# A change to a kernel

A Trainium2 kernel in Tile. Each change is traced through the code before it is run; then its result is given, and at the end why.

## The inputs

From the reference program:

~~~python
D_MODEL = 1024
BATCH = 1
SEQ = 256
DEPTH = 2
GRID_W = 64
CTX_LEN = 256
HEAD_DIM = 64
ATTN_HEADS = 8
KV_HEADS = 2
Q_PER_KV = ATTN_HEADS // KV_HEADS
ATTN_WIDTH = ATTN_HEADS * HEAD_DIM
KV_WIDTH = KV_HEADS * HEAD_DIM
WINDOW = 128
BLOCK = 128
FOURIER_GROUPS = 4
FOURIER_GROUP_DIM = 64
FOURIER_WIDTH = FOURIER_GROUPS * FOURIER_GROUP_DIM
CONV_GROUPS = 4
CONV_WIDTH = 256
CONV_TAPS = 3
MIX_WIDTH = ATTN_WIDTH + FOURIER_WIDTH + CONV_WIDTH
PROJ_SIZES = (ATTN_WIDTH, KV_WIDTH, KV_WIDTH, ATTN_WIDTH,
              FOURIER_WIDTH, FOURIER_WIDTH,
              CONV_WIDTH, CONV_WIDTH, CONV_WIDTH, CONV_WIDTH)
PROJ_WIDTH = 2 * ATTN_WIDTH + 2 * KV_WIDTH + 2 * FOURIER_WIDTH + 4 * CONV_WIDTH
ROPE_FREQS = HEAD_DIM // 4
ROPE_BASE = 10000.0
NORM_EPS = 1e-6
N_EVEN = (DEPTH + 1) // 2
N_ODD = DEPTH // 2
N_MOD = 9
D_FF = 2816
EPS = 1e-6
DA_HEADS = 4
DA_HD = 64
DA_VD = 2 * DA_HD
ML_HEADS = 4
ML_QK = 64
ML_V = 128
ML_CONV = 3
GLA_HEADS = 4
GLA_K = 128
CHUNK = 64
def setup_inputs(seed=0):
    out = dict(first_inputs(seed))
    for name, value in second_inputs(seed + 1).items():
        if name != "x":
            out[name + "_2"] = value
    return out
def setup_inputs(seed=0):
    import zlib
    import numpy as np
    out = dict(_drawn_inputs(seed))
    spreads = {}
    factors = {'b_mod': 3.092,
     'sink': 21.561,
     'conv_b': 8.0,
     'mlstm_conv_b_2': 3.831,
     'mlstm_norm_g_2': 3.322}
    for name, (base, spread) in spreads.items():
        noise = np.random.default_rng([zlib.crc32(name.encode()), seed]).standard_normal(out[name].shape)
        drawn = base * np.exp(spread * noise) if base else spread * noise
        out[name] = jnp.asarray(drawn.astype(out[name].dtype))
    for name, factor in factors.items():
        out[name] = (out[name] * factor).astype(out[name].dtype)
    return out
~~~

## The kernel

This version passes the check below. Parts that the changes do not touch are left out, as marked.

~~~python
from contextlib import ExitStack
import numpy as np
import concourse.bass as bass
import concourse.tile as tile
from concourse import mybir
F32 = mybir.dt.float32
F32R = mybir.dt.float32r
AF = mybir.ActivationFunctionType
ALU = mybir.AluOpType
AX = mybir.AxisListType
PSUM = bass.MemoryType.PSUM
P = 128
D = 1024
KT = 8
N = 256
T = 512
XS = slice(0, 256)
CS = slice(256, 512)
# ... lines 19 to 42 left out
C2A = 0
# ... lines 44 to 55 left out
HB = 1
MS = 4
def constants():
# ... lines 59 to 82 left out
    for g in range(2):
        s = slice(g * 64, g * 64 + 64)
# ... lines 85 to 115 left out
class Kern:
    def __init__(self, tc, I, C, out, dbg=None):
        self.tc, self.nc, self.I, self.C, self.out, self.dbg = tc, tc.nc, I, C, out, dbg
        self.bgq = []
        self.todo = []
    def bg(self, n=1):
        while n > 0 and self.bgq:
            try:
                next(self.bgq[0])
                n -= 1
            except StopIteration:
                self.bgq.pop(0)
    def drain_until(self, gen):
        while any(g is gen for g in self.bgq):
            self.bg()
# ... lines 131 to 171 left out
    def mm3(self, ps, wh, wl, xh, xl, start, stop):
        mm = self.nc.tensor.matmul
        mm(ps, wh, xh, start=start, stop=False)
        mm(ps, wh, xl, start=False, stop=False)
        mm(ps, wl, xh, start=False, stop=stop)
    def row(self, mms, after=None):
        for args, kw in mms:
            if after is None:
                after = self.nc.tensor.matmul(*args, **kw)
            else:
                with self.tc.issue_after(after.ins):
                    after = self.nc.tensor.matmul(*args, **kw)
        return after
    def acc(self):
        return self.pacc.tile([P, T], F32, name="acc", tag="acc")
    def sc(self):
        return self.psc.tile([P, T], F32, name="sc", tag="sc")
    def facc(self):
        self.nacc += 1
        return self.acc() if self.nacc % 5 in (0, 2, 4) else self.sc()
    def wk(self):
        return self.pw.tile([P, T], F32, name="wk", tag="wk")
    def proj(self, chunk, cols, xs, segs, evict=None, korder=False, alloc=None, hook=None, order=None):
# ... lines 195 to 197 left out
        sl = slice(segs[0].start, segs[-1].stop)
        pss = []
        def one(ps, cf, n, k):
            self.mm3(ps[:, sl], cf(hi, k), cf(lo, k), xs[k][0][:, sl], xs[k][1][:, sl], n == 0, n == len(order) - 1)
        if korder:
            pss = [alloc() for _ in cols]
            for n, k in enumerate(order):
                for ps, cf in zip(pss, cols):
                    one(ps, cf, n, k)
        for i, cf in enumerate(cols):
            if not korder:
                pss.append(alloc())
                for n, k in enumerate(order):
                    one(pss[i], cf, n, k)
            if evict is not None:
                evict(i, pss[i])
            if hook is not None:
                hook()
        return pss
    def proj_first(self, tiles, xs, segs):
        pss = [self.facc() for _ in tiles]
        both = list(zip(pss, tiles))
        for s in segs:
            parts = [both] if s is not segs[-1] else [[t for t in both if t[1][0] is ch]
                                                      for ch in dict((id(t[0]), t[0]) for t in tiles).values()]
            for part in parts:
                for k in range(KT):
                    for ps, (ch, cf, _) in part:
                        self.mm3(ps[:, s], cf(ch[0], k), cf(ch[1], k), xs[k][0][:, s], xs[k][1][:, s], k == 0, k == KT - 1)
        for ps, (_, _, ev) in zip(pss, tiles):
            ev(ps)
    def hook(self):
        for g in list(self.todo):
            for _ in range(g[1]):
# ... lines 232 to 242 left out
    def mods_dve(self, w, ncols, cs, dst, bias, vecs=(0, 1)):
# ... lines 244 to 259 left out
        ps = self.wk()
        nv = len(vecs)
        po = ps[:, :nv * nft].rearrange("p (v f) -> p v f", v=nv)
        Rv = R[:, 0:nv].rearrange("p v (f j) -> p j v f", j=4)
        for j in range(4):
            nc.tensor.matmul(po, self.sel[:, j * P:(j + 1) * P], Rv[:, j], start=(j == 0), stop=(j == 3))
        for v in vecs:
            nc.vector.tensor_tensor(dst[:, v], po[:, v], bias, ALU.add)
        yield
    def mods_pe(self, w, ncols, dst, bias, vec, pin=0):
        nc = self.nc
        c0 = 0
        while c0 < ncols:
# ... lines 273 to 287 left out
            row = self.p1.tile([P, 512], F32, name="mrow", tag="mrow", bufs=2)[:, 0:cw]
            nc.scalar.copy(row, ps[:, 0:cw])
            ps2 = self.wk()
            for q in range(nq):
                nc.tensor.transpose(ps2[:, q * P:(q + 1) * P], row[:, q * P:(q + 1) * P], self.ident)
            f = slice(c0 // P, (c0 + 4 * cw) // P)
# ... lines 294 to 318 left out
    class Stat:
# ... lines 320 to 334 left out
        def columns(self, pin=False):
            K, nc = self.K, self.K.nc
            ps = K.wk()
# ... lines 338 to 347 left out
        def finish(self, alloc=None, pin=False):
# ... lines 349 to 351 left out
            ps2 = (alloc or K.wk)()
# ... lines 353 to 408 left out
    def setup(self):
        nc, I, C, cp = self.nc, self.I, self.C, self.cp
        segs = {}
        T0, T1, T2 = [self.p1.tile([P, P], F32, name="vr", tag="vr", bufs=3) for _ in range(3)]
# ... lines 413 to 424 left out
        rows(T0, 0, [("c", one(I["c"][0])), ("cc", one(I["c_ctx"]))], nc.sync)
# ... lines 426 to 431 left out
        rows(T0, 0, [("c2", one(I["c_2"][0])), ("cc2", one(I["c_ctx_2"]))], nc.scalar, 32)
        nc.scalar.activation(T0[32:48, :], T0[32:48, :], AF.Silu)
        rows(T0, 0, [("bmod", two(I["b_mod"])), ("gpre", two(I["g_pre"])), ("gpost", two(I["g_post"]))], nc.scalar, 48)
        s1 = [("adab0", one(I["ada_b_2"][0])), ("normg", three(I["norm_g_2"])), ("fing", one(I["final_g_2"]))]
        s2 = [("adab1", one(I["ada_b_2"][1])), ("mcw", three(I["mlstm_conv_w_2"])), ("mcb", two(I["mlstm_conv_b_2"])),
                            ("dng", two(I["diff_norm_g_2"])), ("mng", I["mlstm_norm_g_2"][0]), ("gng", two(I["gla_norm_g_2"])),
                            ("gbg", three(I["gla_b_gate_2"])), ("convw", three(I["conv_w"])), ("convb", two(I["conv_b"]))]
        def columns(i, Tt, a, b):
            ps = self.wk()
# ... lines 441 to 443 left out
        self.late = [lambda: (columns(0, T0, 32, 64), columns(0, T0, 64, P)),
                     lambda: (rows(T1, 128, s1, RQ(nc)), rows(T2, 256, s2, RQ(nc))),
# ... lines 446 to 448 left out
        self.C2 = cp.tile([P, KT, N], F32, name="C2")
        self.xn = [(self.xnp.tile([P, T], F32R, name=f"xh{k}"), self.xnp.tile([P, T], F32R, name=f"xl{k}"))
                   for k in range(KT)]
        self.m1 = [cp.tile([P, 2, 24], F32, name=f"m1_{l}") for l in range(2)]
        self.m2 = [cp.tile([P, 2, 72], F32, name=f"m2_{l}") for l in range(2)]
    def set_cst(self, base):
        nc = self.nc
        t = self.p1.tile([P, KT, 32], F32, name=f"cst{base}")
        nc.gpsimd.memset(t, 0.0)
        for v in range(2):
            nc.vector.tensor_copy(t[:, :, v], self.vec[:, base + v * 8:base + v * 8 + 8])
        return t
    def load_T(self, src, dst, stat, load=None, act=0):
        nc = self.nc
        raw = load([P, KT, 256]) if load else self.wraw.tile([P, KT, 256], F32, name="wr", tag="wr")
        xt = raw.rearrange("p (t a) c -> p t (a c)", t=2)
        nc.sync.dma_start(xt, src.rearrange("(t p) c -> p t c", p=P))
        for tt in range(2):
            for g in range(2):
                ps = self.wk()
                for j in range(4):
                    nc.tensor.transpose(ps[:, j * P:(j + 1) * P], xt[:, tt, (g * 4 + j) * P:(g * 4 + j + 1) * P], self.ident)
                o = dst[:, g * 4:(g + 1) * 4, tt * P:(tt + 1) * P]
                (nc.scalar.copy if 2 * tt + g < act else nc.vector.tensor_copy)(o, ps.rearrange("p (j n) -> p j n", j=4))
            yield
        for k in range(KT):
            stat.add(dst[:, k])
        yield
    def first_block(self):
        nc, I, tc = self.nc, self.I, self.tc
        V = self.vseg
        st = [self.Stat(self), self.Stat(self)]
        self.rope_tables(self.cp)
        with self.rawpool(RI):
            for _ in self.load_T(I["x"][0], self.X, st[0], self.wload):
                pass
            for i, _ in enumerate(self.mods_pe(I["w_mod"][0, :, 0:2048], 2048, self.m1[0][:, :, 0:16], V["bmod"][:, 0:16],
                                               self.cst, PM)):
                if i == 0:
                    self.late[0]()
                elif i == 3:
                    rbx = st[0].finish(alloc=self.sc)
                elif i == RL:
                    self.late[1]()
        st[0] = rbx
        bga = self.mods_pe(I["w_mod"][0, :, 2048:3072], 1024, self.m1[0][:, :, 16:24], V["bmod"][:, 16:24], self.cst)
        bgb = self.mods_pe(I["w_mod"][1], 3072, self.m1[1], V["bmod"][:, 24:48], self.cst)
        def ada():
            cst = self.set_cst(32)
# ... lines 498 to 506 stand in the diff
        m = self.m1[l]
        A = self.sm.tile([P, 2, KT], F32, name="A1", tag="A", bufs=2)
        self.scaleA(A, m[:, :, 8:16], self.vseg["gpre"][:, l * 8:(l + 1) * 8])
        return A, m[:, :, 0:8]
    def fb_layer(self, l, stats, bga, bgb, AB):
        nc, I, tc = self.nc, self.I, self.tc
        V = self.vseg
        upd = l == 0
        m = self.m1[l]
        A, B = AB
        xn = self.xn
        w = I["w_in"][l]
        if l == 0:
            first = [self.wcols(w, 512)]
            with tc.high_priority(offset=HP):
                self.apply_norm(0, stats[0], A, B)
        qsegs = list(SEGS) if upd else [XS]
        TW = T if upd else N
        nseg = len(qsegs)
        fb = self.fb
        f1 = lambda nm, w_=T, bufs=1: fb.tile([P, w_], F32, name=nm, tag=nm, bufs=bufs)
        four = f1("four", 10 * P)
        nc.scalar.dma_start(four, self.C["four"])
        band = f1("band", 2 * P)
        nc.scalar.dma_start(band, self.C["band"])
        wf = fb.tile([P, 2, P], F32, name="wf")
        nc.gpsimd.memset(wf, 0.0)
        for g in range(4):
            o = (g % 2) * 64
            nc.scalar.dma_start(wf[o:o + 64, g // 2, o:o + 64], I["w_fourier"][l, g])
        sk = fb.tile([P, 2, 8], F32, name="sk")
        nc.scalar.dma_start(sk[:, 0], I["sink"][l:l + 1, :].to_broadcast([P, 8]))
        nc.vector.tensor_scalar(sk[:, 1], sk[:, 0], -1.0, None, ALU.mult)
        rtmp = lambda: fb.tile([P, 2, T], F32, name="E", tag="E", bufs=EB).rearrange("p a (b n) -> p (a b) n", n=N)
        rows = [slice(0, 64), slice(64, 128)]
        fr = lambda nm, w_=T: fb.tile([P, w_], F32R, name=nm, tag=nm)
        kh, klo = [fr("kh0"), fr("kh1")], fr("klo")
        vtok = fb.tile([P, 4, P], F32, name="vtok")
        c01 = [self.col(0), self.col(1)]
        def ev_kv(i, ps):
            if i == 0:
                self.rope(ps, ps[:, XS], rtmp())
                for j in range(2):
                    r = rows[j]
                    nc.scalar.copy(kh[j][r], ps[r])
                    nc.vector.tensor_tensor(klo[r], ps[r], kh[j][r].bitcast(F32), ALU.subtract)
                    nc.scalar.copy(kh[j][rows[1 - j]], ps[r])
            else:
                vT = fb.tile([P, T], F32, name="vT", tag="E", bufs=EB)
                nc.scalar.copy(vT, ps)
                p2 = self.wk()
# ... lines 558 to 565 left out
        def ev_q(i, ps, c=0):
# ... lines 567 to 573 left out
        def softmax(pss, width, E, t):
            sm = fb.tile([P, 4, 2], F32, name="sft", tag="sft", bufs=3)
            for hh, ps in enumerate(pss):
# ... lines 577 to 579 left out
            for hh, ps in enumerate(pss):
# ... lines 581 to 586 left out
                if hh < SA:
                    nc.scalar.activation(E[:, hh, 0:width], E[:, hh, 0:width], AF.Copy, scale=sm[:, 2, hh:hh + 1])
                else:
                    nc.vector.tensor_scalar(E[:, hh, 0:width], E[:, hh, 0:width], sm[:, 2, hh:hh + 1], None, ALU.mult)
        def scores(t, si, i):
            seg = qsegs[si]
            nk = 4 if si == 0 else 2
            ks = slice(0, T) if si == 0 else CS
            E = fb.tile([P, 2, T], F32, name="E", tag="E", bufs=EB)
            pss = [self.sc()[:, 0:nk * P] for _ in range(2)]
            q = [qs[t][hh][:, seg.start + i * P:seg.start + (i + 1) * P] for hh in range(2)]
            full = [((pss[hh], q[hh], kh[hh][:, ks]), dict(start=True, stop=False)) for hh in (1, 0)]
            half = [((pss[hh], q[hh][rows[hh]], klo[rows[hh], ks]), dict(start=False, stop=True)) for hh in (0, 1)]
            self.row(full + half)
            if si == 0:
                b = slice((1 - i) * P, (2 - i) * P)
                for ps in pss:
                    nc.vector.tensor_tensor(ps[:, b], ps[:, b], band[:, i * P:(i + 1) * P], ALU.add)
            softmax(pss, nk * P, E, t)
            return E
        def values(t, si, i, E, pso):
            seg = qsegs[si]
            nk = 4 if si == 0 else 2
            wd = nk * P
            PT = fb.tile([P, 2, 4, P], F32, name="PT", tag="PT", bufs=2)
            for hh in range(2):
                p2 = self.wk()
                for j in range(nk):
                    nc.tensor.transpose(p2[:, j * P:(j + 1) * P], E[:, hh, j * P:(j + 1) * P], self.ident)
                (nc.scalar.copy if hh == 0 else nc.vector.tensor_copy)(
                    PT[:, hh, 0:nk], p2[:, 0:wd].rearrange("p (j n) -> p j n", j=nk))
            o = slice(seg.start + i * P, seg.start + (i + 1) * P)
            self.row([((pso[r, o], vtok[:, j if si == 0 else j + 2, r], PT[:, hh, j]), dict(start=(j == 0), stop=(j == nk - 1)))
                      for j in range(nk) for hh, r in ((1, rows[1]), (0, rows[0]))])
            if i == 1 and si == nseg - 1:
                att[t] = f1(f"qs{t}0", TW)
                nc.scalar.copy(att[t], pso[:, 0:TW])
        def attend():
            last = None
            for t in range(4):
                pso = None
                for si in range(nseg):
                    for i in range(2):
                        E = scores(t, si, i)
                        if last is not None:
                            values(*last)
                        if pso is None:
                            pso = self.wk()
                        last = (t, si, i, E, pso)
                        yield
# ... lines 637 to 645 stand in the diff
        gt = lambda t: fb.tile([P, 2, N + 2], F32, name=f"ga{t}", tag=f"ga{t}")
        tcv = [gt(t) for t in range(2)]
        wide = slice(0, TW)
        def simple(dst):
            def ev(i, ps):
                (nc.scalar.copy if i == 0 else nc.vector.tensor_copy)(dst[i], ps[:, wide])
            return ev
        ff = uf
        def fourier():
            for si, seg in enumerate(qsegs):
                U = fb.tile([P, 2, 2, 2 * P], F32, name="U", tag="PT", bufs=2)
                for tt in range(2):
                    ps = self.wk()
                    for ft in range(2):
                        nc.tensor.matmul(ps[:, ft * 256:(ft + 1) * 256],
                                         uf[ft][:, seg.start + tt * P:seg.start + (tt + 1) * P],
                                         four[:, 0:256], start=True, stop=True)
                    nc.scalar.copy(U[:, tt].rearrange("p a b -> p (a b)"), ps)
                for ft in range(2):
                    ps = self.wk()
                    n = 0
                    for tt in range(2):
                        for cs in range(2):
                            nc.tensor.matmul(ps[:, 0:N], U[:, tt, ft, cs * P:(cs + 1) * P],
                                             four[:, (2 + 4 * cs + 2 * tt) * P:(4 + 4 * cs + 2 * tt) * P],
                                             start=(n == 0), stop=(n == 3))
                            n += 1
                    F = self.sm.tile([P, N], F32, name="nu", tag="nu", bufs=3)
                    nc.vector.tensor_copy(F, ps[:, 0:N])
                    p2 = self.wk()
                    nc.tensor.matmul(p2[:, 0:N], wf[:, ft, :], F, start=True, stop=True)
                    nc.scalar.copy(ff[ft][:, seg], p2[:, 0:N])
        def ev_cc(i, ps):
            for s in range(2):
                nc.gpsimd.memset(tcv[i][:, s, 0:1], 0.0)
                nc.gpsimd.memset(tcv[i][:, s, N + 1:N + 2], 0.0)
            nc.vector.tensor_tensor(tcv[i][:, 0:nseg, 1:N + 1], ps[:, wide].rearrange("p (s n) -> p s n", n=N),
                                    zc[i].rearrange("p (s n) -> p s n", n=N), ALU.mult)
        def conv():
            cw, cb = V["convw"], V["convb"]
            for i in range(2):
                y3 = zc[i].rearrange("p (s n) -> p s n", n=N)
                t3 = tcv[i][:, 0:nseg]
                wc = lambda tap: cw[:, l * 6 + tap * 2 + i:l * 6 + tap * 2 + i + 1]
                nc.vector.tensor_scalar(y3, t3[:, :, 0:N], wc(0), cb[:, l * 2 + i:l * 2 + i + 1], ALU.mult, ALU.add)
                nc.vector.scalar_tensor_tensor(y3, t3[:, :, 1:N + 1], wc(1), y3, ALU.mult, ALU.add)
                nc.vector.scalar_tensor_tensor(y3, t3[:, :, 2:N + 2], wc(2), y3, ALU.mult, ALU.add)
                nc.vector.tensor_tensor(zc[i], zc[i], bc[i], ALU.mult)
        if l == 0:
            for _ in self.load_T(I["ctx"][0], self.C1, stats[1], self.wload, CA):
                pass
            first.append(headchunk(0, 0))
            pss = [[self.facc() for _ in c01] for _ in first]
            for v, seg in enumerate(SEGS):
                if v == 1:
                    self.norm_seg(1, stats[1], A, B, PX)
                for j, ch in enumerate(first):
                    for i, cf in enumerate(c01):
                        for k in range(KT):
                            self.mm3(pss[j][i][:, seg], cf(ch[0], k), cf(ch[1], k), xn[k][0][:, seg], xn[k][1][:, seg],
                                     k == 0, k == KT - 1)
                        if v == 1:
                            (ev_q if j else ev_kv)(i, pss[j][i])
            self.late[2]()
            q_proj(1, hook=hook)
        else:
            bgs = lambda n: (lambda: self.bg(n))
# ... lines 713 to 740 left out
        def gate(k0, lst, gates):
            for i, (a, g) in enumerate(zip(lst, gates)):
                tc.keep_in_program_order(nc.scalar.activation(g, g, AF.Silu))
                for seg in qsegs:
                    nc.vector.tensor_tensor(g[:, seg], a[:, seg], g[:, seg], ALU.mult)
                merged.append((k0 + i, g))
        self.proj(headchunk(768, 0), c01, xn, qsegs, simple(ga[0:2]), hook=hook)
        for _ in att_gen:
            pass
        self.drain_until(bgb)
        self.nextAB = self.fb_AB(1) if l == 0 else self.normAB(0, 0)
        if l == 1:
            self.res[1] = self.C2
# ... lines 754 to 756 left out
        gate(4, ff, gf)
        gate(6, zc, gc)
        gate(0, [att[0], att[1]], ga[0:2])
        self.proj(headchunk(768, 1), c01, xn, qsegs, simple(ga[2:4]))
        gate(2, [att[2], att[3]], ga[2:4])
        wo = I["w_out"][l]
# ... lines 763 to 765 left out
        if l == 1:
            self.apply_norm(1, self.c2stat.finish(), *self.nextAB)
        order = [4, 5, 6, 7, 0, 1, 2, 3]
        ys = [fb.tile([P, 2, T], F32, name="E", tag="E", bufs=EB) for _ in range(3)]
        ys.append(fb.tile([P, 4, N], F32, name="PT", tag="PT", bufs=2).rearrange("p (a b) n -> p a (b n)", a=2))
        y = [ys[k // 2][:, k % 2, 0:TW] for k in range(KT)]
        pst = [self.Stat(self) for _ in qsegs]
        post = []
        def wo_chunk(c):
            cs_ = slice(c * 256, (c + 1) * 256)
# ... lines 776 to 779 left out
        for v, seg in enumerate(qsegs):
# ... lines 781 to 798 left out
            post.append(fin())
# ... lines 800 to 802 left out
    def second_block(self):
        nc, I, tc = self.nc, self.I, self.tc
        V = self.vseg
        cs2 = self.vec[:, 32:48]
        ada = I["ada_w_2"]
        mk = lambda l, a, b, vecs=(0, 1): self.mods_dve(ada[l, :, a * D:b * D], (b - a) * D, cs2,
                                                         self.m2[l][:, :, a * 8:b * 8], V[f"adab{l}"][:, a * 8:b * 8], vecs)
        self.res[1] = self.C2
        with self.modpool():
            g = mk(0, 3, 9)
            self.bgq.append(g)
# ... lines 814 to 820 left out
        with self.modpool():
            g = mk(1, 0, 3)
            self.bgq.append(g)
# ... lines 824 to 827 left out
        with self.modpool():
            g1 = mk(1, 3, 5)
            g = mk(1, 5, 9, (0,))
            self.bgq += [g1, g]
# ... lines 832 to 839 left out
        with tc.tile_pool(name="fin", bufs=1, reuse_waits="tile") as fp:
            pss = {}
            for k in range(KT):
                t = self.sm.tile([P, N], F32, name="nu", tag="nu", bufs=3)
                nc.scalar.activation(t, self.X[:, k], AF.Copy, scale=V["fing"][:, k:k + 1])
                for tt in range(2):
                    if k % 4 == 0:
                        pss[tt, k // 4] = self.facc()
                    nc.tensor.transpose(pss[tt, k // 4][:, (k % 4) * P:(k % 4 + 1) * P], t[:, tt * P:(tt + 1) * P], self.ident)
            y = stats[0].columns()
            for g in range(2):
                for tt in range(2):
                    o = fp.tile([P, 512], F32, name="osb", tag="osb", bufs=4)
                    if tt:
                        nc.vector.tensor_scalar(o, pss[tt, g], y[:, tt:tt + 1], None, ALU.mult)
                    else:
                        nc.scalar.activation(o, pss[tt, g], AF.Copy, scale=y[:, tt:tt + 1])
# ... lines 857 to 876 left out
    def ffn(self, l, which, segs, stats, ni, cfirst=0):
        nc, I, tc = self.nc, self.I, self.tc
# ... lines 879 to 890 left out
        wi, wo = I["ffn_w_in_2"][l, which], I["ffn_w_out_2"][l, which]
        out = [self.Stat(self) for _ in segs]
        with self.rawpool(RF), tc.tile_pool(name="ff", bufs=1, reuse_waits="tile") as ff:
# ... lines 894 to 906 left out
            def pairs(g, sg, korder=False):
                ca = self.wcols(wi, g * 256)
                cb = self.wcols(wi, 2816 + g * 256)
                sl = slice(sg[0].start, sg[-1].stop)
                if korder:
                    ps = [self.facc() for _ in range(4)]
# ... lines 913 to 926 left out
                if g >= SK[ni // 2 + 2 * l]:
                    self.bg(BP[ni // 2 + 2 * l])
            def outs(k0, k1, last):
                for v, sg in enumerate([[s] for s in segs] if last else [segs]):
                    for _, c, ch in self.twice(v, lambda c: self.wcols(wo, c * 256, 256, k0, k1 - k0), W3):
# ... lines 932 to 940 left out
                        if not last:
                            self.bg(BO[ni // 2 + 2 * l])
# ... lines 943 to 958 left out
    def tokproj(self, chunk, xn, tts, evict):
        mm = self.nc.tensor.matmul
        hi, lo = chunk
        for a in range(0, len(tts), 2):
            ps = self.acc()
            for b, tt in enumerate(tts[a:a + 2]):
                o = ps[:, b * 256:(b + 1) * 256]
                s = slice(tt * P, (tt + 1) * P)
                for k in range(KT):
                    mm(o, xn[k][0][:, s], hi[:, k, :], start=(k == 0), stop=False)
                    mm(o, xn[k][0][:, s], lo[:, k, :], start=False, stop=False)
                    mm(o, xn[k][1][:, s], hi[:, k, :], start=False, stop=(k == KT - 1))
            evict(tts[a], ps)
    def padchunk(self, w, groups):
# ... lines 973 to 975 left out
        c0 = min(c for _, c, _ in groups)
        n = sum(n for _, _, n in groups)
# ... lines 978 to 985 left out
    def rope(self, ps, dst, tmp=None):
# ... lines 987 to 1006 left out
    def gated_out(self, w, G, segs, order, xs=None, hook=None, ready=None):
        nc = self.nc
        out = [self.Stat(self) for _ in segs]
# ... lines 1010 to 1021 left out
    def even_mixer(self, stats):
        nc, I, tc = self.nc, self.I, self.tc
        V = self.vseg
# ... lines 1025 to 1028 left out
        w = I["even_w_in_2"][0]
        c01 = [self.col(0), self.col(1)]
        mm = nc.tensor.matmul
        hook = self.hook
        with tc.tile_pool(name="ev", bufs=1, reuse_waits="tile") as ev:
# ... lines 1034 to 1039 left out
            for i in range(4):
                nc.gpsimd.dma_start(gb[32 * i:32 * i + 4, :], I["mlstm_gate_b_2"][0, i:i + 1, :].rearrange("a b -> b a"))
            dl = ev.tile([1, 4, 64], F32, name="dl")
            nc.gpsimd.dma_start(dl, I["diff_lambda_2"])
# ... lines 1044 to 1065 left out
            def ev_g(_, ps):
                nc.vector.tensor_scalar(R1, ps, gb, None, ALU.add)
            self.proj(gch, [lambda wt, k: wt[:, k, :]], xn, SEGS, ev_g)
            I_, F_ = slice(0, 36), slice(64, 100)
# ... lines 1070 to 1073 left out
            def lam_gate_rows():
# ... lines 1075 to 1086 left out
                for dr in range(2):
                    r = slice(64 + 32 * dr, 68 + 32 * dr)
# ... lines 1089 to 1094 left out
                for dr in range(2):
                    r = slice(32 * dr, 32 * dr + 4)
# ... lines 1097 to 1113 left out
                psl = self.wk()
                mm(psl[:, 0:1], self.ones[0:1, :], lam[:, 3:4], start=True, stop=True)
                nc.vector.tensor_scalar(nlam, psl[:, 0:1], -1.0, None, ALU.mult)
                ps = self.wk()
# ... lines 1118 to 1134 left out
            def mlstm():
                for hh in range(4):
                    r = slice(64 * (hh % 2), 64 * (hh % 2) + 64)
                    q, kk = mq[r, hh // 2], mq[r, 2 + hh // 2]
                    Es = []
                    for dr in range(2):
                        row = dr * 32 + hh
                        pm = self.wk()
                        mm(pm, self.ident[:, row:row + 1].to_broadcast([P, P]), R3, start=True, stop=True)
# ... lines 1144 to 1147 left out
                        ex = lambda o, i_, c_: nc.scalar.activation(o, i_, AF.Exp, bias=gcol[:, c_, row:row + 1])
# ... lines 1149 to 1160 left out
                        Es.append(E)
# ... lines 1162 to 1165 left out
                    for i in range(3):
                        S = self.sc()
                        if i == 0:
                            mm(S, kb(2), q, start=True, stop=True)
                        elif i == 1:
                            mm(S[:, 0:256], kb(3), q[:, CS], start=True, stop=True)
                            mm(S[:, 256:512], kb(3), q[:, XS], start=True, stop=True)
                        else:
                            for b, (kt_, qt_) in enumerate(((0, 1), (0, 0), (1, 1), (1, 0))):
                                mm(S[:, b * P:(b + 1) * P], kb(kt_), qb(qt_), start=True, stop=True)
                        for dr in range(2):
                            a, b = rng[dr][i]
                            o = Es[dr][:, i, a:b]
                            nc.vector.scalar_tensor_tensor(o, S[:, a:b], 0.125, o, ALU.mult, ALU.mult)
# ... lines 1180 to 1184 left out
                    for tt in range(4):
                        po = self.wk()
                        for dr in range(2):
                            L = blk[dr][tt]
                            for n_, (kt_, sl_, b_) in enumerate(L):
                                mm(po[:, dr * 130:dr * 130 + 130], Es[dr][:, sl_, b_ * P:(b_ + 1) * P], V1[:, kt_, hh],
                                   start=(n_ == 0), stop=(n_ == len(L) - 1))
                        pv = po[:, 0:260].rearrange("p (d f) -> p d f", d=2)
# ... lines 1193 to 1226 left out
            def dattn(units):
                for h, sis in units:
                    c0, hc = h // 2, h % 2
                    for si in sis:
                        nk = 4 if si == 0 else 2
                        wd = nk * P
                        for i in range(2):
# ... lines 1234 to 1236 left out
                            for c in range(2):
                                r = slice(64 * c, 64 * c + 64)
                                ps = self.sc()
                                mm(ps[:, 0:wd], dq[c0][r, hc, tt * P:(tt + 1) * P],
# ... lines 1241 to 1249 left out
                            p2 = self.wk()
                            for j in range(nk):
                                nc.tensor.transpose(p2[:, j * P:(j + 1) * P], E[:, 0, j * P:(j + 1) * P], self.ident)
                            PT = ev.tile([P, 4, P], F32, name="PT", tag="PT", bufs=2)
                            (nc.scalar.copy if i else nc.vector.tensor_copy)(PT[:, 0:nk], p2[:, 0:wd].rearrange("p (j n) -> p j n", j=nk))
                            po = self.wk()
                            for j in range(nk):
                                jj = j if si == 0 else j + 2
                                mm(po[:, 0:P], PT[:, j], dv[c0][:, jj, hc * P:(hc + 1) * P], start=(j == 0), stop=(j == nk - 1))
                            nc.scalar.copy(ot[:, tt, h * P:(h + 1) * P], po[:, 0:P])
                            jk = self.sm.tile([P, P], F32, name="dg", tag="dg", bufs=3)
                            nc.scalar.activation(jk, po[:, 0:P], AF.Square, accum_out=oss[:, tt, h:h + 1])
                            yield
            self.todo.append((mlstm(), MS))
# ... lines 1264 to 1266 left out
            self.todo.append((dattn([(0, (0, 1)), (1, (0, 1))]), 1))
# ... lines 1268 to 1274 left out
            def merge_d(si):
# ... lines 1276 to 1280 left out
                for hh in range(4):
                    ps = self.wk()
# ... lines 1283 to 1287 left out
            def merge_m(si):
                s = SEGS[si]
                for hh in range(4):
                    ps = self.wk()
# ... lines 1292 to 1295 left out
            def tail():
                yield from dattn([(2, (0,)), (3, (0,))])
                for _ in range(ID):
# ... lines 1299 to 1303 left out
            self.todo.append((tail(), TS))
# ... lines 1305 to 1312 left out
            return self.gated_out(I["even_w_out_2"][0], self.m2[0][:, :, 40:48], SEGS, EO, hook=hook, ready=self.finish_todo)
    def odd_mixer(self, stats):
        nc, I, tc = self.nc, self.I, self.tc
        V = self.vseg
# ... lines 1317 to 1319 left out
        w = I["odd_w_in_2"][0]
        c01 = [self.col(0), self.col(1)]
        mm = nc.tensor.matmul
        with self.rawpool(RO), tc.tile_pool(name="od", bufs=1, reuse_waits="tile") as od:
# ... lines 1324 to 1329 left out
            for d in range(2):
                nc.gpsimd.dma_start(wg[16 * d:16 * d + 16, d, :], I["gla_w_gate_2"][0, d])
            lrT = od.tile([P, T], F32, name="lrT")
            vt = od.tile([P, 4, D], F32, name="vt")
# ... lines 1334 to 1336 left out
            kT, qT, gs, kds, ats = {}, {}, {}, {}, {}
            def p_k(c, korder=False):
                def ev(i, ps):
                    kT[2 * c + i] = b2("kT", T, 3)
                    (nc.vector.tensor_copy if i else nc.scalar.copy)(kT[2 * c + i], ps)
                self.proj(self.wcols(w, 512 + 256 * c), c01, xn, SEGS, ev, korder=korder, hook=hook)
            at = [-1000]
            def p_q(c, korder=False):
                def ev(i, ps):
                    qT[2 * c + i] = b2("qT", N, 4)
                    (nc.vector.tensor_copy if i else nc.scalar.copy)(qT[2 * c + i], ps[:, XS])
                self.proj(self.wcols(w, 256 * c), c01, xn, [XS], ev, korder=korder, hook=hook)
            def p_v(c):
                def ev(tt, ps):
                    nc.scalar.copy(vt[:, tt:tt + 2, c * 256:(c + 1) * 256], ps.rearrange("p (t f) -> p t f", t=2))
# ... lines 1352 to 1363 left out
            def gates(h):
                ps, z, lb = [], [], []
                zl[h] = z, lb
                for d in range(2):
                    ps.append(self.wk())
                    mm(ps[d], wg[:, d, h * P:(h + 1) * P], lrT, start=True, stop=True)
                for d in range(2):
                    bcol = V["gbg"][:, d * 4 + h:d * 4 + h + 1]
                    z.append(b2("z", T))
                    lb.append(b2("lb", T))
# ... lines 1374 to 1377 left out
            def decays(h):
# ... lines 1379 to 1384 left out
                for d in range(2):
# ... lines 1386 to 1389 left out
                    sc = b2("scx")
                    if d == 0:
                        nc.gpsimd.memset(sc[:, N - 1:N], 0.0)
                        nc.vector.tensor_tensor_scan(sc[:, 0:N - 1][:, ::-1], one.to_broadcast([P, N - 1]), z[d][:, N + 1:T][:, ::-1],
                                                     0.0, ALU.mult, ALU.add)
                    else:
                        nc.gpsimd.memset(sc[:, 0:1], 0.0)
                        nc.vector.tensor_tensor_scan(sc[:, 1:N], one.to_broadcast([P, N - 1]), z[d][:, N:T - 1], 0.0, ALU.mult, ALU.add)
# ... lines 1398 to 1404 left out
                    for o, i_, sg in ((ebl, b3[:, :, e], s16), (qe, bc, s16), (ke, bc, -s16), (t, t, s16), (sc, sc, s16)):
                        ins = nc.scalar.activation(o, i_, AF.Exp, scale=sg)
                        if PIN and not acts:
                            tc.keep_in_program_order(ins)
                        acts.append(ins)
                    gs[h, d] = (qe, ke, t, sc, ebl)
                for d in range(2):
                    qe, ke, kd, kc, ebl = gs[h, d]
                    nc.vector.scalar_tensor_tensor(qe, qT[h], float(128 ** -0.5), qe, ALU.mult, ALU.mult)
                    nc.vector.tensor_tensor(ke, kT[h][:, XS], ke, ALU.mult)
                    nc.vector.tensor_tensor(kd, kT[h][:, XS], kd, ALU.mult)
                    nc.vector.tensor_tensor(kc, kT[h][:, CS], kc, ALU.mult)
            def turn(h):
                for d in range(2):
                    qe, ke, kd, kc, ebl = gs[h, d]
                    ps = self.wk()
                    for i in range(2):
                        nc.tensor.transpose(ps[:, i * P:(i + 1) * P], kd[:, i * P:(i + 1) * P], self.ident)
                        nc.tensor.transpose(ps[:, (2 + i) * P:(3 + i) * P], kc[:, i * P:(i + 1) * P], self.ident)
                    kdt = od.tile([P, 4, P], F32, name="kdt", tag="kdt", bufs=8)
                    nc.scalar.copy(kdt.rearrange("p a b -> p (a b)"), ps)
                    kds[h, d] = kdt
            def intra(h):
                at = od.tile([P, 2, P], F32, name="atile", tag="atile", bufs=4)
                nc.gpsimd.memset(at, 0.0)
                ps = self.wk()
                for d in range(2):
                    qe, ke = gs[h, d][0], gs[h, d][1]
                    for i in range(2):
                        s = slice(i * P, (i + 1) * P)
                        mm(ps[:, (2 * d + i) * P:(2 * d + i + 1) * P], ke[:, s], qe[:, s], start=True, stop=True)
                pv = ps.rearrange("p (d i n) -> p d i n", d=2, i=2)
                for hf in range(2):
                    r = slice(64 * hf, 64 * hf + 64)
                    o = at[r, :, r]
                    m_ = lambda d: glm[r, None, d, :].to_broadcast([64, 2, 64])
                    nc.vector.tensor_tensor(o, pv[r, 0, :, r], m_(0), ALU.mult)
                    tb = od.tile([P, 2, 64], F32, name="tb", tag="tb", bufs=2)
                    nc.vector.tensor_tensor(tb[r], pv[r, 1, :, r], m_(1), ALU.mult)
                    nc.vector.tensor_tensor(o, o, tb[r], ALU.add)
                ats[h] = at
            S, po, osbs = {}, {}, {}
            vh = lambda h: slice(h * 256, (h + 1) * 256)
            def begin(h, alloc):
                for d in range(2):
                    ps = self.wk()
                    for j in range(2):
                        mm(ps[:, 0:256], kds[h, d][:, 2 + j], vt[:, 2 + j, vh(h)], start=(j == 0), stop=(j == 1))
                    S[h, d] = od.tile([P, 256], F32, name="S", tag="S", bufs=6)
                    nc.scalar.copy(S[h, d], ps[:, 0:256])
                b = alloc()
                po[h] = [b[:, 0:256], b[:, 256:512]]
# ... lines 1457 to 1471 stand in the diff
                osb = osbs[h] = od.tile([P, 2, 256], F32, name="osb", tag="osb", bufs=1)
                for i in range(2):
                    jk = self.sm.tile([P, N], F32, name="sq", tag="sq", bufs=3)
                    nc.scalar.activation(jk, po[h][i], AF.Square, accum_out=ss[:, i:i + 1])
                y = self.rsqrt_cols(ss, 2, 1.0 / 256.0)
                for i in range(2):
                    nc.vector.tensor_scalar(osb[:, i], po[h][i], y[:, i:i + 1], None, ALU.mult)
            hx = [(hi[:, CS], lo[:, CS]) for hi, lo in xn]
            def gate(h):
                ps = self.wk()
                for j in range(2):
                    for i in range(2):
                        nc.tensor.transpose(ps[:, (2 * j + i) * P:(2 * j + i + 1) * P], osbs[h][:, i, j * P:(j + 1) * P], self.ident)
                for j in range(2):
                    k = 2 * h + j
                    nc.vector.scalar_tensor_tensor(rr[:, k], ps[:, j * 256:(j + 1) * 256], V["gng"][:, j:j + 1], rr[:, k],
                                                   ALU.mult, ALU.mult)
# ... lines 1489 to 1519 stand in the diff
            p_v(2)
# ... lines 1521 to 1527 stand in the diff
        for tt in range(2):
            o = fp.tile([P, D], F32, name="osb", tag="osb", bufs=2)
            for g in range(2):
                ps = self.wk()
                for j in range(4):
                    k = g * 4 + j
                    s_ = self.X[:, k, tt * P:(tt + 1) * P] if src is None else src[k][:, tt * P:(tt + 1) * P]
                    nc.tensor.transpose(ps[:, j * P:(j + 1) * P], s_, self.ident)
                (nc.scalar.copy if g else nc.vector.tensor_copy)(o[:, g * 512:(g + 1) * 512], ps)
            nc.sync.dma_start(self.out[0, tt * P:(tt + 1) * P, :], o)
_INS = ['x', 'c', 'ctx', 'c_ctx', 'w_mod', 'b_mod', 'g_pre', 'g_post', 'w_in', 'w_out', 'sink', 'w_fourier', 'conv_w', 'conv_b',
        'c_2', 'ctx_2', 'c_ctx_2', 'ada_w_2', 'ada_b_2', 'norm_g_2', 'ffn_w_in_2', 'ffn_w_out_2', 'even_w_in_2', 'even_w_out_2',
        'diff_lambda_2', 'diff_norm_g_2', 'mlstm_conv_w_2', 'mlstm_conv_b_2', 'mlstm_gate_b_2', 'mlstm_norm_g_2', 'odd_w_in_2',
        'odd_w_out_2', 'gla_w_gate_2', 'gla_b_gate_2', 'gla_norm_g_2', 'final_g_2']
_OUTS = [((1, 256, 1024), 'float32')]
def kernel(**inputs):
    import numpy as _np
    import concourse.bacc as _bacc
    import concourse.tile as _tile
    from concourse import mybir as _mybir
    from concourse.bass_utils import run_bass_kernel_spmd as _run
    nc = _bacc.Bacc("TRN2", target_bir_lowering=False, num_devices=1)
    arrays, aps, cst = {}, {}, {}
    for name in _INS:
        a = _np.ascontiguousarray(inputs[name])
        arrays[f"in_{name}_dram"] = a
        aps[name] = nc.dram_tensor(f"in_{name}_dram", a.shape, _mybir.dt.from_np(a.dtype), kind="ExternalInput").ap()
    for name, a in constants().items():
        a = _np.ascontiguousarray(a)
        arrays[f"const_{name}_dram"] = a
        cst[name] = nc.dram_tensor(f"const_{name}_dram", a.shape, _mybir.dt.from_np(a.dtype), kind="ExternalInput").ap()
    shape, dtype = _OUTS[0]
    out = nc.dram_tensor("out_0_dram", shape, _mybir.dt.from_np(_np.dtype(dtype)), kind="ExternalOutput").ap()
    with _tile.TileContext(nc) as tc:
        Kern(tc, aps, cst, out).run()
    r = _run(nc, [arrays], core_ids=[0])
    return r.results[0]["out_0_dram"]
~~~

## The check

Each version is built for the chip and then run in the instruction-level simulator with its race detector on. The run must end, and the outputs must be finite and agree with the reference within bounds. A version can fail by a data race, a semaphore race, a deadlock, NaN or inf, wrong values, a read of memory that it has not written, or a refusal by the build. The simulator fills memory that was never written with NaN and refuses most reads of bytes that still belong to an earlier tile. Tile gives a tile its slot at its first write; tiles of one tag take their slots in the order in which the code first writes them, while other ready work may be reordered; a deadlock over slots is found when the kernel is built.

## Change 1, to the kernel above

~~~diff
--- before.py
+++ after.py
@@ -498,9 +498,10 @@
             yield from self.mods_pe(I["ada_w_2"][0, :, 0:3072], 3072, self.m2[0][:, :, 0:24], V["adab0"][:, 0:24], cst)
         bgc = ada()
         self.c2stat = self.Stat(self)
-        self.bgq = [bga, bgb, self.load_T(I["ctx_2"][0], self.C2, self.c2stat, act=C2A), bgc]
+        self.bgq = [bga, bgb, self.load_T(I["ctx_2"][0], self.C2, self.c2stat, act=C2A)]
         with self.rawpool(RB), tc.tile_pool(name="fb", bufs=1, reuse_waits="tile") as self.fb:
             self.fb_layer(0, st, bga, bgb, self.fb_AB(0))
+            self.bgq.append(bgc)
             if self.dbg != "fb0":
                 self.fb_layer(1, self.nstat, None, bgc, self.nextAB)
     def fb_AB(self, l):
@@ -637,9 +638,11 @@
             values(*last)
             yield
         att_gen = attend()
+        early = [6 if l == 0 else 0]
         def hook():
             next(att_gen, None)
-            self.bg(HB)
+            self.bg(HB + (early[0] > 0))
+            early[0] -= 1
         gf = [f1(f"gf{t}", TW) for t in range(2)]
         uf = [f1(f"uf{t}", TW) for t in range(2)]
         zc = [f1(f"zc{t}", TW) for t in range(2)]
@@ -1457,15 +1460,18 @@
                 for i in range(2):
                     mm(po[h][i], ats[h][:, i], vt[:, i, vh(h)], start=(i == 0), stop=False)
             def advance(h, step):
+                at_ = []
                 for d in range(2):
                     c = 3 - step if d else step
-                    i, r = c // 2, slice(64 * (c % 2), 64 * (c % 2) + 64)
-                    mm(po[h][i][r], gs[h, d][0][:, c * 64:(c + 1) * 64], S[h, d], start=False, stop=(step == 3))
-                    if step < 3:
-                        ps = self.wk()
-                        mm(ps[:, 0:256], kds[h, d][r, i], vt[r, i, vh(h)], start=True, stop=True)
+                    at_.append((d, c, c // 2, slice(64 * (c % 2), 64 * (c % 2) + 64)))
+                pss = [self.wk()[:, 0:256] for _ in range(2)] if step < 3 else []
+                self.row([((po[h][i][r], gs[h, d][0][:, c * 64:(c + 1) * 64], S[h, d]), dict(start=False, stop=(step == 3)))
+                          for d, c, i, r in at_[::-1]])
+                if step < 3:
+                    self.row([((pss[d], kds[h, d][r, i], vt[r, i, vh(h)]), dict(start=True, stop=True)) for d, c, i, r in at_])
+                    for d, c, i, r in at_:
                         s2 = od.tile([P, 256], F32, name="S", tag="S", bufs=6)
-                        nc.vector.scalar_tensor_tensor(s2, S[h, d], gs[h, d][4][:, c:c + 1], ps[:, 0:256], ALU.mult, ALU.add)
+                        nc.vector.scalar_tensor_tensor(s2, S[h, d], gs[h, d][4][:, c:c + 1], pss[d], ALU.mult, ALU.add)
                         S[h, d] = s2
             def norm(h):
                 ss = od.tile([P, 2], F32, name="gss", tag="gss", bufs=2)
@@ -1489,31 +1495,34 @@
                     self.hilo(hx[k], XS, rr[:, k])
             plan.update({
                 0: [(gates, 0)],
-                1: [(decays, 0)],
-                2: [(turn, 0), (gates, 1)],
-                3: [(intra, 0), (decays, 1)],
-                4: [(turn, 1), (gates, 2)],
-                5: [(begin, 0, self.sc), (intra, 1), (decays, 2)],
-                6: [(advance, 0, 0), (turn, 2), (begin, 1, self.sc), (gates, 3)],
-                7: [(advance, 0, 1), (advance, 1, 0), (intra, 2), (decays, 3)],
-                8: [(advance, 0, 2), (advance, 1, 1), (turn, 3)],
-                9: [(advance, 0, 3), (advance, 1, 2), (intra, 3)],
-                10: [(norm, 0), (advance, 1, 3)],
-                11: [(gate, 0), (norm, 1), (begin, 2, self.sc)],
-                12: [(advance, 2, 0), (begin, 3, self.sc)],
-                13: [(advance, 2, 1), (advance, 3, 0), (gate, 1)],
-                14: [(advance, 2, 2), (advance, 3, 1)],
-                15: [(advance, 2, 3), (advance, 3, 2)],
-                16: [(norm, 2), (advance, 3, 3)],
-                17: [(gate, 2), (norm, 3)],
+                2: [(decays, 0)],
+                3: [(gates, 1)],
+                4: [(turn, 0)],
+                5: [(intra, 0), (decays, 1)],
+                6: [(gates, 2)],
+                7: [(turn, 1), (begin, 0, self.sc)],
+                8: [(advance, 0, 0), (intra, 1), (decays, 2)],
+                9: [(advance, 0, 1), (begin, 1, self.sc), (gates, 3)],
+                10: [(advance, 0, 2), (advance, 1, 0), (turn, 2)],
+                11: [(advance, 0, 3), (advance, 1, 1), (intra, 2), (decays, 3)],
+                12: [(norm, 0), (advance, 1, 2)],
+                13: [(advance, 1, 3), (turn, 3), (begin, 2, self.sc)],
+                14: [(advance, 2, 0), (intra, 3)],
+                15: [(gate, 0), (advance, 2, 1)],
+                16: [(norm, 1), (advance, 2, 2), (begin, 3, self.sc)],
+                17: [(gate, 1), (advance, 2, 3), (advance, 3, 0)],
+                18: [(norm, 2), (advance, 3, 1)],
+                19: [(gate, 2), (advance, 3, 2)],
+                20: [(advance, 3, 3), (norm, 3)],
+                21: [(gate, 3)],
             })
             p_q(0, True)
-            p_q(1)
             self.norm_seg(1, stats[1], A, B, PO)
-            p_k(0, True)
             self.proj(self.padchunk(w, [(0, 3072, 32)]), [lambda wt, k: wt[:, k, :]], xn, SEGS,
                       lambda i, ps: nc.scalar.copy(lrT, ps))
             at[0] = 0
+            p_q(1)
+            p_k(0, True)
             p_v(0)
             p_k(1)
             p_v(1)
@@ -1521,7 +1530,6 @@
             p_v(3)
             for h in range(4):
                 p_r(h)
-            gate(3)
             return self.gated_out(I["odd_w_out_2"][0], self.m2[1][:, :, 40:48], [XS], list(range(KT)), hx)
     def store_T(self, fp, src=None):
         nc = self.nc
~~~

### Trace

1. The hunks, in order.
- `first_block`: `bgc` leaves the initial `bgq` and is appended between the two `fb_layer` calls.
- `fb_layer`'s `hook`: the first six calls of layer 0 pull two background units instead of one.
- `advance`: the two `po` matmuls go through `self.row`, d=1 first. The two state matmuls write two `wk` tiles held together. Tag `S` (6 slots) is written after both.
- `plan`: 22 keys, 0 to 21, instead of 18; `gate(3)` moves in at 21.
- `p_q(1)` and `p_k(0, True)` move after the `lrT` projection and after `at[0] = 0`.
- The explicit `gate(3)` is removed.

2. `bgc`: is it complete before its results are used? Layer 1 receives it as its `bgb` parameter, and `self.drain_until(bgb)` pulls until that generator has left the queue. It is in the queue by then, since the append precedes the call. `bg` serves only the head, so the `ctx_2` `load_T` ahead of it finishes too. Only then do `self.normAB(0, 0)` and `self.res[1] = self.C2` run. Layer 0 drains its own `bgb`, with `bga` ahead of it. `ada()` is lazy: `set_cst(32)` runs at its first pull, after layer 0, inside the same `rawpool(RB)`; `self.vec` and `adab0` are filled by the late loads, so later is no worse. Closed.

3. `hook`: `early` starts at 6 in layer 0. Calls 1 to 6 give `HB + 1 = 2` and call 7 gives 1. In layer 1 it starts at 0 and goes negative, giving 1. An empty queue stops `bg` through `while n > 0 and self.bgq`. Can two successive pulls strand a slot? The second pull follows the first in program order, in the same generator or the next. Generator order is unchanged. The `mods_pe` lines that hold tiles over a yield are left out.

4. `advance`, step 0 by hand. d=0: c=0, i=0, r=0:64. d=1: c=3, i=1, r=64:128. Step 1: c=1 (i=0, r=64:128) and c=2 (i=1, r=0:64). Step 3: c=3 and c=0. The parities always differ, and so does `i`, so the two `po` writes fall in different quadrants and different column halves of the bank. Both contract over 128 partitions, so they are not different row tiles. Does swapping them alter sums? Each adds to its own region with `start=False`, after `begin` wrote every row of both halves. The swap is harmless.

5. State matmuls: operands `kds[h, d][r, i]` and `vt[r, i, vh(h)]` cover 64 partitions, with opposite r for the two d, so they are two different row tiles. Could they collide in one bank? The Trainium skill's PSUM page warns that different row tiles must not write one bank concurrently. Here `pss` holds two separate `wk()` tiles of [128, 512] fp32, 2 KiB each, hence two banks. The `scalar_tensor_tensor` has one PSUM input (`pss[d]`), SBUF `S` and an SBUF scalar, all from partition 0: legal. The pair d/`pss[d]` matches.

6. Two `wk` at once: `gates` also writes two `wk` tiles before consuming either. First-write order is `pss[0]`, `pss[1]`, the same as the chain in `row`, and no other `wk` is taken between. No circular wait.

7. Tag `S`, 6 slots. With heads 0 and 1 active at step 10: four live, plus two `s2` gives six. The old `S` pair is released by its matmul and its update. `begin(2)` at 13 follows `advance(1, 3)`, `begin(3)` at 16 follows `advance(2, 2)`. At most six live. It fits exactly.

8. Hook count. The code before reaches key 17 through `p_v` x4, `p_k(1)` and `p_r` x4; its trailing `gate(3)` needs `osbs[3]` from `norm(3)` at key 17, so those gave at least 18 calls. `p_q(1)` and `p_k(0)` add two each through `proj`'s per-column `hook()`, giving 22. Key 21 is reached. The body of the odd hook is left out; two calls per projection makes 18 exactly. Assignment: `p_q(1)` 0-1, `p_k(0)` 2-3, `p_v(0)` 4-5, `p_k(1)` 6-7, `p_v(1)` 8-9, `p_v(2)` 10-11, `p_v(3)` 12-13, `p_r` 14-21.

9. Producers before users. `gates(0)` at 0: `lrT` is projected before `at[0] = 0`. `decays(0)` at 2: `proj` calls `evict(0, ...)` before `hook()`, so `kT[0]` exists; `qT[0]` came earlier. `decays(1)` at 5, `decays(2)` at 8 and `decays(3)` at 11 follow `kT[1]` (3), `kT[2]` (6), `kT[3]` (7). `begin(0)` at 7 follows `turn` 4, `intra` 5 and `p_v(0)`. `begin(1)` at 9 needs all of `p_v(1)`, whose second copy precedes its hook in `ev` if the hook follows the copy; the hook line is left out, the copy is the first line of `ev`. `begin(2)` at 13 and `begin(3)` at 16 have slack.

10. `gate(h)` needs `rr[:, 2h]` and `rr[:, 2h+1]`: `p_r(h)` ends at 15, 17, 19, 21, exactly the gate keys, with the evict ahead of the hook. `gate` also overwrites CS columns of `xn` through `hx`. Would a projection still read them? `p_v(3)` ends at 13 and gate(0) is at 15; `p_r` ran beside gates before as well, and its range is in left-out lines.

11. Slots. `kT` has 3: `kT[3]` reuses `kT[0]`, last read by `decays(0)` at 2. `osb` has 1: norm/gate run 12/15, 16/17, 18/19, 20/21, strictly alternating. `sc` holders: heads 0,1 until norm(0) at 12; 1,2 until 16, where `norm(1)` precedes `begin(3)`; then 2,3. Two at most, as before. `z`/`lb`: `gates(h+1)` at 3, 6, 9 follows `decays(h)` at 2, 5, 8. `kd`/`kc`: `turn` 4, 7, 10 precedes `decays` 5, 8, 11. `ke`: `intra` at 5, 8, 11 is listed ahead of the same key's `decays`. `qe` lives to `advance(h, 3)`: head 0 ends at 11 ahead of `decays(3)`, so fewer live than before. Every release precedes its reuse in program order.

12. Forecast: no step leads to a failure. The riskiest new access is the adjacent pair of row-tile matmuls, closed by `pss = [self.wk()[:, 0:256] for _ in range(2)]`, which gives separate banks. What remains is hook placement and slot counts in left-out lines. A pass is expected.

Verdict before the run: it passes the check (chance of passing: 84 in 100).

### Result

The version passed the check. It also gave the right result on a Trainium2 chip.

## Why change 1 passed

A near version read memory that it had not written, or went out of bounds:

~~~text
RuntimeError: Attempt to read data for sbuf tensor rr_16670 (id: 1737) accessed memory that's potentially conflicting with
  - sa_16178 (line 900, 
~~~

From that version to this one:

~~~diff
--- before.py
+++ after.py
@@ -1507,12 +1507,12 @@
                 11: [(advance, 0, 3), (advance, 1, 1), (intra, 2), (decays, 3)],
                 12: [(norm, 0), (advance, 1, 2)],
-                13: [(gate, 0), (advance, 1, 3), (turn, 3), (begin, 2, self.sc)],
-                14: [(norm, 1), (advance, 2, 0), (intra, 3)],
-                15: [(gate, 1), (advance, 2, 1), (begin, 3, self.sc)],
-                16: [(advance, 2, 2), (advance, 3, 0)],
-                17: [(advance, 2, 3), (advance, 3, 1)],
-                18: [(norm, 2), (advance, 3, 2)],
-                19: [(gate, 2), (advance, 3, 3)],
-                20: [(norm, 3)],
+                13: [(advance, 1, 3), (turn, 3), (begin, 2, self.sc)],
+                14: [(advance, 2, 0), (intra, 3)],
+                15: [(gate, 0), (advance, 2, 1)],
+                16: [(norm, 1), (advance, 2, 2), (begin, 3, self.sc)],
+                17: [(gate, 1), (advance, 2, 3), (advance, 3, 0)],
+                18: [(norm, 2), (advance, 3, 1)],
+                19: [(gate, 2), (advance, 3, 2)],
+                20: [(advance, 3, 3), (norm, 3)],
                 21: [(gate, 3)],
             })
~~~

The change most easily breaks where the plan's keys meet the projections that write `rr`. `gate(h)` multiplies into `rr[:, k]` for `k = 2 * h + j`, so both columns of head h must be written by `p_r(h)` before that key comes up. If each projection calls the hook twice, `p_q(1)`, `p_k(0, True)`, `p_v(0)`, `p_k(1)`, `p_v(1)`, `p_v(2)` and `p_v(3)` take keys 0 to 13 and `p_r(0)` takes 14 and 15. `15: [(gate, 0), (advance, 2, 1)]` is then the first key at which both columns exist, and `17: [(gate, 1), ...]` is the first for head 1.

The near version had `(gate, 0)` at 13 and `(gate, 1)` at 15, each two keys earlier, ahead of `p_r` for its head. Its run stopped on a read of `rr_16670` whose bytes still conflicted with `sa_16178`: `rr` had not been written there, so the bytes still belonged to the earlier tile. The message names the tensor, not the reading instruction; `gate(0)` at 13 is the likely one. The later heads sat at 19 and 21 in both versions.

The trace in hindsight. The forecast was right. Step 10 decided it: gates at 15, 17, 19 and 21 coincide with the end of `p_r(h)`, with the eviction ahead of the hook. Step 8 supplied the count.

False, step 1: the new plan has 21 keys, not 22, because it has no key 1; the highest key is still 21, so no later step is affected. Misjudged, step 12: it names the row-tile pair as riskiest; the near version broke at the gate keys instead.

Steps 8 to 10 rested on left-out lines: the odd hook, `p_r` and `p_v`'s hook. Step 3 left open the `mods_pe` lines that hold tiles over a yield, and step 12 the slot counts in left-out lines. The pass settles these for the simulator, and the chip result was also right.

To carry over. When a hook-driven plan is renumbered or projections are moved around it, count hook calls per projection and check that each planned reader's key falls no earlier than the eviction that writes its tile.
